# A change to a kernel

A Trainium2 kernel in raw Bass. Each change is traced through the code before it is run; then its result is given, and at the end why.

## The inputs

From the reference program:

~~~python
D_MODEL = 1024
BATCH = 1
SEQ = 512
DEPTH = 2
A_WIDTH = 512
A_GROUPS = 8
A_CHUNK = 128
B_HEADS = 8
B_NOPE = 64
B_ROPE = 32
B_VDIM = 64
B_QK = B_NOPE + B_ROPE
B_Q_LORA = 384
B_KV_LORA = 256
Q_BLOCK = 128
ROPE_BASE = 10000.0
C_HEADS = 8
C_DK = 64
C_DV = 64
C_CONV = 4
C_CHUNK = 64
C_QKV = C_HEADS * (2 * C_DK + C_DV)
C_Z = C_HEADS * C_DV
N_BRANCH = 3
BRANCH_WIDTH = 512
D_FF = 4 * D_MODEL
EPS = 1e-6
SPLIT_SIZES = (A_WIDTH, A_WIDTH, B_Q_LORA, B_KV_LORA, B_ROPE, C_QKV, C_Z, C_HEADS, C_HEADS, N_BRANCH * D_MODEL)
D_IN = 2 * A_WIDTH + B_Q_LORA + B_KV_LORA + B_ROPE + C_QKV + C_Z + 2 * C_HEADS + N_BRANCH * D_MODEL
kernel_name = "hybrid_gated_gmlp_mla_deltanet"
_drawn_inputs = setup_inputs
def setup_inputs(seed: int = 0) -> dict:
    key = jax.random.key(seed)
    ks = jax.random.split(key, 24)
    f32 = jnp.float32
    def nrm(k, shape, scale):
        return jax.random.normal(k, shape, f32) * scale
    def gain(k, shape):
        return 1.0 + 0.02 * jax.random.normal(k, shape, f32)
    x = jax.random.normal(ks[0], (BATCH, SEQ, D_MODEL), f32)
    offset = jax.random.randint(ks[1], (BATCH, 1), 0, 4096, dtype=jnp.int32)
    positions = offset + jnp.arange(SEQ, dtype=jnp.int32)[None, :]
    dt = jnp.exp(jax.random.uniform(ks[15], (DEPTH, C_HEADS), f32) * (jnp.log(0.1) - jnp.log(0.001)) + jnp.log(0.001))
    return {
        "x": x,
        "positions": positions,
        "norm1_g": gain(ks[2], (DEPTH, D_MODEL)),
        "w_in": nrm(ks[3], (DEPTH, D_MODEL, D_IN), D_MODEL ** -0.5),
        "sgu_norm_g": gain(ks[4], (DEPTH, A_WIDTH)),
        "w_spatial": nrm(ks[5], (DEPTH, A_GROUPS, A_CHUNK, A_CHUNK), A_CHUNK ** -0.5),
        "b_spatial": gain(ks[6], (DEPTH, A_GROUPS, A_CHUNK)),
        "q_lat_norm_g": gain(ks[7], (DEPTH, B_Q_LORA)),
        "w_q_up": nrm(ks[8], (DEPTH, B_Q_LORA, B_HEADS * B_QK), B_Q_LORA ** -0.5),
        "kv_lat_norm_g": gain(ks[9], (DEPTH, B_KV_LORA)),
        "w_kv_up": nrm(ks[10], (DEPTH, B_KV_LORA, B_HEADS * (B_NOPE + B_VDIM)), B_KV_LORA ** -0.5),
        "q_norm_g": gain(ks[11], (DEPTH, B_QK)),
        "k_norm_g": gain(ks[12], (DEPTH, B_QK)),
        "conv_w": nrm(ks[13], (DEPTH, C_CONV, C_QKV), C_CONV ** -0.5),
        "a_log": jnp.log(jax.random.uniform(ks[14], (DEPTH, C_HEADS), f32, 1.0, 16.0)),
        "dt_bias": dt + jnp.log(-jnp.expm1(-dt)),
        "o_norm_g": gain(ks[16], (DEPTH, C_DV)),
        "w_branch": nrm(ks[17], (DEPTH, N_BRANCH, BRANCH_WIDTH, D_MODEL), BRANCH_WIDTH ** -0.5),
        "w_out": nrm(ks[18], (DEPTH, D_MODEL, D_MODEL), D_MODEL ** -0.5),
        "norm2_g": gain(ks[19], (DEPTH, D_MODEL)),
        "w_ff1": nrm(ks[20], (DEPTH, D_MODEL, D_FF), D_MODEL ** -0.5),
        "w_ff2": nrm(ks[21], (DEPTH, D_FF, D_MODEL), D_FF ** -0.5),
    }
def setup_inputs(seed=0):
    import zlib
    import numpy as np
    out = dict(_drawn_inputs(seed))
    spreads = {}
    factors = {'norm1_g': 2.69,
     'sgu_norm_g': 8.0,
     'b_spatial': 6.48,
     'q_lat_norm_g': 8.0,
     'kv_lat_norm_g': 8.0,
     'q_norm_g': 8.0,
     'k_norm_g': 8.0,
     'o_norm_g': 6.561}
    for name, (base, spread) in spreads.items():
        noise = np.random.default_rng([zlib.crc32(name.encode()), seed]).standard_normal(out[name].shape)
        drawn = base * np.exp(spread * noise) if base else spread * noise
        out[name] = __import__('jax').numpy.asarray(drawn.astype(out[name].dtype))
    for name, factor in factors.items():
        out[name] = (out[name] * factor).astype(out[name].dtype)
    return out
~~~

## The kernel

This version passes the check below. Parts that the changes do not touch are left out, as marked.

~~~python
from contextlib import ExitStack
import numpy as np
import concourse.bass as bass
from concourse import mybir
F32 = mybir.dt.float32
F32R = mybir.dt.float32r
I32 = mybir.dt.int32
BF16 = mybir.dt.bfloat16
ALU = mybir.AluOpType
ACT = mybir.ActivationFunctionType
AX = mybir.AxisListType
P = 128
DEPTH = 2
SEQ = 512
D = 1024
TT = SEQ // P
KD = D // P
A_WIDTH, A_GROUPS = 512, 8
HEADS = 8
PAIRS = HEADS // 2
# ... lines 21 to 23 left out
CHUNK, CDIM = 64, 64
CHUNKS = SEQ // CHUNK
# ... lines 26 to 42 left out
def chains(step):
    return [(par, step - par) for par in range(2) if 0 <= step - par < CHUNKS]
TILES = (
    [("misc", 0)]
    + [("k", j) for j in range(4)] + [("q", j) for j in range(4)] + [("v", j) for j in range(4)]
    + [("lat", j) for j in range(5)] + [("z", j) for j in range(4)] + [("av", j) for j in range(3)]
    + [("gate2", d) for d in range(KD)] + [("av", 3)]
    + [("au", j) for j in range(4)] + [("gate1", d) for d in range(KD)]
    + [("gate0", d) for d in range(KD)]
)
TILE_NO = {t: n for n, t in enumerate(TILES)}
def unit_order():
    order = []
    for t in TILES:
        if t == ("av", 3):
            order += [("kvup", c) for c in range(2)]
        order.append(t)
        if t == ("av", 3):
# ... lines 61 to 69 left out
U = len(UNITS)
UCOLS = 1024
RAW, RING = 2, 4
FF0 = UNIT_NO[("ff1", 0)]
assert U % RING == 0 and FF0 % RING == 0
CST = {}
_at = 0
for _name, _n in (("ident", P), ("incl", P), ("ind", PAIRS * 8), ("block", P), ("ones", P), ("causal", P), ("tril", P),
                  ("freq", ROPE // 2), ("pair", PAIRS * P), ("sel", HEADS * P), ("strict", P), ("level", 6 * P), ("reset", SEQ)):
    CST[_name] = (_at, _at + _n)
    _at += _n
# ... lines 81 to 87 stand in the diff
                  ("qg", ROPE), ("kg", ROPE), ("qgt", 1), ("kgt", 1), ("alog", 1), ("dt", 1), ("bsp", P), ("wsp", A_GROUPS * P)):
    PRM[_name] = (_at, _at + _n)
    _at += _n
NPRM = _at
ROUND = 1.5 * 2.0 ** 23
TWO_PI = (6.28125, 8117 * 2.0 ** -22, 2 * np.pi - 6.28125 - 8117 * 2.0 ** -22)
ROPE_STEPS = 16
class Steps:
    def __init__(self):
        self.n = 0
    def next(self):
        self.n += 1
        return self.n
class PerLayer:
    unit_split = U; unit_done = U
    x_stored = 16; prm_loaded = 16; x_loaded = 16
    h_lo = 16; x_copied = 16; sq_ready = 16; acc_step = 14; stat_summed = 2; rl_done = 2; rstd_ready = 2
    act_tile = 12; csq_ready = 8; csq_summed = 8
    soft_abs = 1; soft_ln = 1; soft_done = 1; decay_rows = 1; g_turned = 1; g_token = 1; cum_done = 1; ln_done = 1; egl_done = 1
    weights_done = 1; rows_split = 1; a_turned = 1; c_turned = 1; b_turned = 1; a_rows = 1; c_rows = 1; bsplit_ready = 1; token_done = 1
    expo_done = 8; decay_done = 8; gram_done = 8; gated_done = 8; k_turned = 4; v_turned = 4; tok_scaled = 8
# ... lines 109 to 115 stand in the diff
    lsq_ready = 5; lsq_step = 5; lln_done = 2; linv_ready = 2; lat_val = 5; lat_hi = 5; lat_lo = 5; kr_turned = 1; kr_copied = 1; kr_placed = 1
    up_done = 12; up_copied = 16; rope_tables = 1; qkss_ready = 2; qk_root = 2; qkr_ready = 2; qk_scaled = 1; rope_first = 3; rope_second = 3; rope_high = 3; qk_ready = 3; qk_turned = 8
    qk_copied_a = 6; qk_copied_v = 2
    score_done = 32; row_max = 32; max_done = 32; prob_done = 32; pT_done = 32; pT_copied = 32; pv_done = 16
    pinv_ready = 4; inv_spread = 4; inv_copied = 4; ob_ready = 4
    av_ready = 4; asq_ready = 4; asq_step = 4; ainv_ready = 1; au_ready = 4; av_scaled = 4; av_turned = 4; vtok_ready = 4
    wsp_masked = 1; wsp_turned = 2; wsp_copied = 2; sv_done = 4
    sums_full = 30; x_added = 40; relu_done = 32; f_hi = 32; f_lo = 32; fsq_step = 32
    bank_read = 27
def hybrid_trunk(nc, stream, params, x, positions, constants, out):
    with ExitStack() as ctx:
        def sb(name, shape, dt=F32):
            return ctx.enter_context(nc.sbuf_tensor(name, shape, dt))
        def sem(name):
            return ctx.enter_context(nc.semaphore(name))
        identb, causalb = sb("identb", [P, P], BF16), sb("causalb", [P, P], BF16)
        krope, trig = sb("krope", [P, TT, ROPE]), sb("trig", [P, 2, TT, ROPE // 2])
        sb("front", [P, (FRONT - 1536) // 4])
        hHi, hLo = sb("hHi", [P, KD, SEQ], F32R), sb("hLo", [P, KD, SEQ], F32R)
# ... lines 135 to 138 left out
        headr, pairr = sb("headr", [P, HEADS, P], F32R), sb("pairr", [P, 2, PAIRS, P], F32R)
# ... lines 140 to 143 left out
        eglb, expa = sb("eglb", [P, PAIRS, CHUNKS + 1]), sb("expa", [HEADS, 1])
# ... lines 145 to 150 left out
        sb("back", [P, BACK // 4])
        def at(kib, name, shape, dt=F32):
# ... lines 153 to 157 left out
        selin = at(32, "selin", [STACK, (PAIRS + HEADS) * P])
        xT, merged = at(0, "xT", [P, KD, SEQ]), at(16, "merged", [P, KD, SEQ])
# ... lines 160 to 164 left out
        kqT, vT = at(0, "kqT", [P, 2, PAIRS, SEQ]), at(16, "vT", [P, PAIRS, SEQ])
# ... lines 166 to 171 left out
        kqe = at(24, "kqe", [P, PAIRS, TT, 2, 2, CHUNK])
# ... lines 173 to 176 left out
        r, vnew = at(56, "r", [P, PAIRS, 64]), at(58, "vnew", [P, 2, PAIRS, 64])
        state, sdec = at(88, "state", [P, PAIRS, 64]), at(90, "sdec", [P, PAIRS, 64])
# ... lines 179 to 196 left out
        ps = ctx.enter_context(nc.psum_tensor("ps", [P, 8, 512], F32))
# ... lines 198 to 214 left out
        acc_step, stat_summed, rl_done, rstd_ready = sem("acc_step"), sem("stat_summed"), sem("rl_done"), sem("rstd_ready")
        act_tile, csq_ready, csq_summed = sem("act_tile"), sem("csq_ready"), sem("csq_summed")
        soft_abs, soft_ln, soft_done, cum_done = sem("soft_abs"), sem("soft_ln"), sem("soft_done"), sem("cum_done")
        decay_rows, g_turned, g_token, ln_done = sem("decay_rows"), sem("g_turned"), sem("g_token"), sem("ln_done")
        egl_done, weights_done, rows_split = sem("egl_done"), sem("weights_done"), sem("rows_split")
        a_turned, c_turned, b_turned = sem("a_turned"), sem("c_turned"), sem("b_turned")
        a_rows, c_rows, bsplit_ready, token_done = sem("a_rows"), sem("c_rows"), sem("bsplit_ready"), sem("token_done")
        expo_done, decay_done, gram_done, gated_done = sem("expo_done"), sem("decay_done"), sem("gram_done"), sem("gated_done")
        k_turned, v_turned, tok_scaled = sem("k_turned"), sem("v_turned"), sem("tok_scaled")
        qk_bcast, qk_exp, kqe_done = sem("qk_bcast"), sem("qk_exp"), sem("kqe_done")
        lanes_in, lanes_zero, lanes_set = sem("lanes_in"), sem("lanes_zero"), sem("lanes_set")
# ... lines 226 to 232 stand in the diff
        on_done, o_token_turned = sem("on_done"), sem("o_token_turned")
        z_scaled, gate_scaled = sem("z_scaled"), sem("gate_scaled")
        z_ready, oval_ready, bval_ready = sem("z_ready"), sem("oval_ready"), sem("bval_ready")
        b_hi, b_lo = sem("b_hi"), sem("b_lo")
        y_read, m_ready, m_hi, m_lo = sem("y_read"), sem("m_ready"), sem("m_hi"), sem("m_lo")
        lsq_ready, lsq_step, linv_ready, lat_val = sem("lsq_ready"), sem("lsq_step"), sem("linv_ready"), sem("lat_val")
        lln_done = sem("lln_done")
        lat_hi, lat_lo, kr_turned, kr_copied = sem("lat_hi"), sem("lat_lo"), sem("kr_turned"), sem("kr_copied")
        kr_placed = sem("kr_placed")
        rope_tables, qk_scaled, row_max_done = sem("rope_tables"), sem("qk_scaled"), sem("row_max_done")
        rope_first, rope_high, rope_second = sem("rope_first"), sem("rope_high"), sem("rope_second")
# ... lines 244 to 257 left out
        vector_step, scalar_step = sem("vector_step"), sem("scalar_step")
        bank_read = [sem(f"bank_read{bank}") for bank in range(2)]
        per = PerLayer
# ... lines 261 to 304 left out
        def _(pe):
            pe.wait_ge(ident_in, 16)
            for layer in range(DEPTH):
                mm = nc.tensor.matmul
                def S(n):
                    return ps[:, 2 + n]
                def passes(o, l, lc, r, rc, start, stop):
                    (lh, ll), (rh, rl) = l, r
                    mm(o, lh[lc], rh[rc], start=start, stop=False)
                    mm(o, lh[lc], rl[rc], start=False, stop=False)
                    return mm(o, ll[lc], rh[rc], start=False, stop=stop)
                def turn_x():
                    for d in range(KD):
# ... lines 318 to 326 left out
                def sum_stream(norm):
                    pe.wait_ge(acc_step, 7 * norm + 7)
                    pe.wait_ge(tables_in, 64)
                    mm(S(2), c("ones"), acc[:], start=True, stop=True).then_inc(stat_summed, 1)
# ... lines 331 to 357 left out
                def project(tile, steps=range(KD)):
                    n, u = TILE_NO[tile], UNIT_NO[tile]
                    if steps[0] == 0:
                        if n >= 2:
                            pe.wait_ge(bank_read[n % 2], layer * per.bank_read + n // 2)
                        pe.wait_ge(unit_split, layer * per.unit_split + u + 1)
                    slot = u % RING
                    for k in steps:
                        if n == 0:
                            pe.wait_ge(h_lo, layer * per.h_lo + k + 1)
                        last = passes(bank_of(n), (wHi, wLo), np.s_[:, slot, k * P:(k + 1) * P], (hHi, hLo), np.s_[:, k], k == 0, k == KD - 1)
                    if steps[-1] == KD - 1:
                        last.then_inc(unit_done, 1)
                def sum_squares(i):
                    pe.wait_ge(csq_ready, layer * per.csq_ready + i + 1)
                    for t in range(TT):
                        at = (i // 4 * TT + t) * HEADS + 2 * (i % 4)
                        last = mm(S(0)[:, at:at + 2], csq[:, i % 2, t * P:(t + 1) * P], c("ind", i % 4, 8)[:, 2 * (i % 4):2 * (i % 4) + 2],
# ... lines 376 to 383 left out
                def cumulate():
                    pe.wait_ge(g_token, layer * per.g_token + 1)
                    pe.wait_ge(tri_done, 1)
                    mm(S(2)[:, 0:32], tri[:], gtok[:, :, 0:HEADS], start=True, stop=True)
                    mm(S(2)[:, 32:64], c("block"), gtok[:, :, 0:HEADS], start=True, stop=True)
                    for par in range(2):
                        last = mm(S(1)[64 * par:64 * par + 64, 256:288], c("ones")[:, 0:64], gone[:, :, :, par::2], start=True, stop=True)
# ... lines 391 to 397 left out
                def exponents(tt, par):
                    m = 2 * tt + par
                    e = S(4 + par)
# ... lines 401 to 406 left out
                    mm(e, identr[:], inclr[:].unsqueeze(1).broadcast_to([P, 8, CHUNK]), start=True, stop=False)
                    mm(e, bsplit[:, tt * P:(tt + 1) * P], headr[:, par::2, 0:CHUNK].unsqueeze(2).broadcast_to([P, PAIRS, 2, CHUNK]),
                       start=False, stop=False)
                    for j in range(PAIRS):
                        last = mm(e[:, j * P:(j + 1) * P], headr[:, 2 * j + par], rowsr[:, tt], start=False, stop=j == 3)
                    last.then_inc(expo_done, 1)
                def gram(tt):
# ... lines 414 to 417 left out
                    for j in range(PAIRS):
                        for par in range(2):
                            half = np.s_[64 * par:64 * par + 64]
                            for ch in range(2):
                                ts = np.s_[tt * P + 64 * ch:tt * P + 64 * ch + 64]
                                last = mm(S(par)[64 * ch:64 * ch + 64, j * P:(j + 1) * P], kqT[half, 0, j, ts], kqT[half, :, j, ts],
                                          start=True, stop=True)
                    last.then_inc(gram_done, 2)
                def prep(tt):
# ... lines 427 to 434 left out
                    for j in range(PAIRS):
                        last = nc.tensor.transpose(S(pair)[:, j * P:(j + 1) * P], kqT[:, 0, j, ts], ident)
                    last.then_inc(k_turned, 1)
                    for j in range(PAIRS):
                        last = nc.tensor.transpose(S(pair + 1)[:, j * P:(j + 1) * P], vT[:, j, ts], ident)
                    last.then_inc(v_turned, 1)
                def spread_rows(n):
# ... lines 442 to 445 left out
                    mm(S(2 + n % 2), pairr[:, n % 2, n // 2], rowsr[:].rearrange("p t k s -> p (t k s)"), start=True, stop=True
# ... lines 447 to 457 left out
                def lower_products():
                    pe.wait_ge(inv_placed, layer * per.inv_placed + 1)
                    pe.wait_ge(linv_ready, layer * per.linv_ready + 2)
                    pe.wait_ge(kr_copied, layer * per.kr_copied + 1)
                    for hf in range(2):
                        for n in range(16):
                            g = 16 * hf + n
                            tt, h = divmod(g, HEADS)
                            for ch in range(2):
                                last = mm(S(2 + 2 * hf + ch)[64 * ch + 32:64 * ch + 64, 32 * n:32 * n + 32],
                                          gated[64 * ch:64 * ch + 32, tt, 0, h, 32:64], upper[64 * ch:64 * ch + 32, g], start=True, stop=True)
                        last.then_inc(lower_done, 2)
                        project(("z", 3), range(4 * hf, 4 * hf + 4))
# ... lines 471 to 476 stand in the diff
                            tt, h = divmod(g, HEADS)
                            for ch in range(2):
# ... lines 479 to 485 stand in the diff
                    cs = lambda par: np.s_[64 * par:64 * par + 64]
                    if step == 0:
# ... lines 488 to 507 stand in the diff
                            h = 2 * j + par
# ... lines 509 to 522 stand in the diff
                                    h = 2 * j + par
# ... lines 524 to 533 stand in the diff
                            hs = np.s_[64 * (m % 2):64 * (m % 2) + 64]
                            last = mm(S(step % 2)[hs, j * 64:j * 64 + 64], gated[hs, m // 2, 1, 2 * j + par], vnew[hs, step % 2, j],
                                      start=m == 0 and j == 0, stop=j == PAIRS - 1, skip_group_check=True)
                    last.then_inc(o_done, 1)
                def turn_delta_output(tt):
                    pe.wait_ge(on_done, layer * per.on_done + tt + 1)
                    if tt >= 2:
                        pe.wait_ge(oval_ready, layer * per.oval_ready + tt - 1)
                    for j in range(PAIRS):
                        last = nc.tensor.transpose(S(4 + tt % 2)[:, j * P:(j + 1) * P], o_tm[:, tt, j * P:(j + 1) * P], ident)
                    last.then_inc(o_token_turned, 1)
                def branch_out(br, first, beside=None):
                    for d2 in range(4):
                        if d2 == 0 and first == 0:
                            project((f"gate{br}", 0), range(0, 2))
                            turn_delta_output(2)
                            project((f"gate{br}", 0), range(2, 6))
                            turn_delta_output(3)
                            project((f"gate{br}", 0), range(6, KD))
                        else:
                            project((f"gate{br}", 2 * d2))
                        if d2 == 0 and first == 1:
                            sum_av()
                        project((f"gate{br}", 2 * d2 + 1))
# ... lines 558 to 572 left out
                if layer == 0:
                    turn_x()
                    for k in range(6):
                        project(("misc", 0), range(k, k + 1))
                        project(("k", 0), range(k, k + 1))
                    sum_stream(0)
                    project(("misc", 0), range(6, KD))
                    project(("k", 0), range(6, KD))
                else:
                    project(("misc", 0))
                    sum_stream(2 * layer)
                for i in range(12):
                    if i or layer:
                        project((("k", "q", "v")[i // 4], i % 4))
# ... lines 587 to 600 left out
                for j in range(5):
                    if j == 1:
                        project(("lat", 1), range(0, 2))
                        prep(0)
                        project(("lat", 1), range(2, KD))
                    else:
                        project(("lat", j))
                    if 1 <= j < 4:
                        prep(j)
                project(("z", 0))
# ... lines 611 to 614 left out
                for j in range(5):
                    pe.wait_ge(lsq_ready, layer * per.lsq_ready + j + 1)
                    last = mm(S(2 if j < 3 else 3), c("ones"), lsq[:, j % 2], start=j in (0, 3), stop=j in (2, 4))
                    last.then_inc(lsq_step, 1)
                project(("z", 1))
                project(("z", 2))
                lower_products()
                corner_products()
                for step in range(CHUNKS + 1):
                    recur(step)
                turn_delta_output(1)
                project(("av", 2))
# ... lines 627 to 670 left out
                project(("av", 3))
# ... lines 672 to 676 left out
                def scores(n):
# ... lines 678 to 682 left out
                    mm(bank[:, 0:w], qhT[0:QK, h, i * P:w], khT[0:QK, h, 0:w], start=True, stop=False)
                    mm(bank[:, i * P:w], identb[:], causalb[:], start=False, stop=True).then_inc(score_done, 1)
# ... lines 685 to 693 left out
                def weigh_pair(pair):
# ... lines 695 to 698 left out
                    for kb in range(i + 1):
                        for par in range(2):
                            h = 2 * j + par
                            last = mm(S(4 + i % 2)[64 * par:64 * par + 64, j * P:(j + 1) * P], vtm[:, kb, h * 64:h * 64 + 64],
                                      probT[:, (2 * pair + par) % 4, kb * P:(kb + 1) * P], start=kb == 0, stop=kb == i, skip_group_check=True)
                    last.then_inc(pv_done, 1)
                def spread_sums(i):
# ... lines 706 to 708 left out
                    for h in range(HEADS):
                        last = mm(output_bank(i)[64 * (h % 2):64 * (h % 2) + 64, h // 2 * P:(h // 2 + 1) * P],
                                  pinv[:, i % 2, h:h + 1].broadcast_to([P, 64]), ident, start=True, stop=True)
                    last.then_inc(inv_spread, 1)
                for n in range(32 + 2):
                    if n < 32:
# ... lines 715 to 717 left out
                        project(("au", n // 8), range(n % 8, n % 8 + 1))
# ... lines 719 to 725 left out
                def sum_av():
                    for j in range(4):
                        pe.wait_ge(asq_ready, layer * per.asq_ready + j + 1)
                        mm(S(0), c("ones"), asq[:, j % 2], start=j == 0, stop=j == 3).then_inc(asq_step, 1)
# ... lines 730 to 744 left out
                def mix_tokens(j):
# ... lines 746 to 749 left out
                    mm(o, pairr[:, 0, j], biasr[:].unsqueeze(1).broadcast_to([P, TT, P]), start=True, stop=False,
                       skip_group_check=True)
                    for t in range(TT):
                        for par in range(2):
                            g = 2 * j + par
                            last = mm(o[64 * par:64 * par + 64, t * P:(t + 1) * P], vtok[:, t, g * 64:g * 64 + 64], wspT[:, g],
                                      start=False, stop=t == 3, skip_group_check=True)
# ... lines 757 to 769 left out
                for q in range(4):
                    b = q % 2
                    for f in range(8):
# ... lines 773 to 778 left out
                        for k in range(KD):
                            if n == 0:
                                pe.wait_ge(h_lo, layer * per.h_lo + 8 + k + 1)
                            last = passes(bank_of(f), (wHi, wLo), np.s_[:, slot, k * P:(k + 1) * P], (hHi, hLo), np.s_[:, k], k == 0, k == KD - 1)
# ... lines 783 to 795 left out
                if layer == DEPTH - 1:
                    for d in range(4, KD):
                        turn_out(d)
        @block.scalar
        def _(act):
            act.dma_start(cst[:, 0:P], constants[:, 0:P]).then_inc(ident_in, 16)
            act.dma_start(prm[:, 0:PRM["bsp"][0]], params[0][:, 0:PRM["bsp"][0]]).then_inc(prm_loaded, 16)
            nc.scalar.preload_act_table(ACT.Ln)
            def stream_high(norm, ready, count):
# ... lines 805 to 810 left out
                for d in range(KD):
# ... lines 812 to 816 left out
                square(KD - 1)
# ... lines 818 to 830 left out
            for ch in range(2):
                rows = np.s_[64 * ch:64 * ch + STACK]
                nc.scalar.copy(pairr[rows, ch].rearrange("p j n -> p (j n)"), selin[:, 0:PAIRS * P])
                nc.scalar.copy(headr[rows, :, 64 * ch:64 * ch + 64], selin[:, PAIRS * P:].rearrange("p (h n) -> p h n", h=HEADS)[:, :, 0:64])
# ... lines 835 to 838 left out
            steps = Steps()
            for layer in range(DEPTH):
                f = nc.scalar.activation
                def S(n):
                    return ps[:, 2 + n]
                def inverse_root(o, i, scale):
                    f(o, i, ACT.Ln, bias=epsb[0:o.shape[0]], scale=scale).then_inc(scalar_step, 1)
                    act.wait_ge(scalar_step, steps.next())
                    return f(o, o, ACT.Exp, scale=-0.5)
                def branch_gates(br, first, after=None):
                    gate = sg if first else sg2
                    for d in range(KD):
# ... lines 851 to 885 left out
                for i in range(9):
                    if i == 1:
                        act.wait_ge(soft_abs, layer * per.soft_abs + 1)
                        f(arow[0:STACK], arow[0:STACK], ACT.Exp, scale=-1.0).then_inc(scalar_step, 1)
                        act.wait_ge(scalar_step, steps.next())
                        f(expa[:], p("alog", parts=HEADS), ACT.Exp)
                        f(arow[0:STACK], arow[0:STACK], ACT.Ln, bias=1.0).then_inc(soft_ln, 1)
                    if i == 8:
# ... lines 894 to 898 left out
                        for par in range(2):
                            rows = np.s_[64 * par:64 * par + 64]
                            ins = f(eglb[rows, :, par:par + CHUNKS].rearrange("p j (t c) -> p c t j", c=2),
# ... lines 902 to 954 left out
                for hf in range(2):
                    for ch in range(2):
                        act.wait_ge(lower_done, layer * per.lower_done + 2 * hf + ch + 1)
                        rows = np.s_[64 * ch + 32:64 * ch + 64]
                        f(lower[rows, 16 * hf:16 * hf + 16].rearrange("p n s -> p (n s)"), S(2 + 2 * hf + ch)[rows], ACT.Copy, scale=-1.0
                          ).then_inc(lower_copied, 1)
                    if hf == 0:
                        take_z(2)
                for hf in range(2):
                    for ch in range(2):
                        rows = np.s_[64 * ch:64 * ch + 32]
                        act.wait_ge(corner_done, layer * per.corner_done + 2 * hf + ch + 1)
                        nc.scalar.copy(gated[rows, 2 * hf:2 * hf + 2, 0, :, 32:64],
                                       S((4 + 2 * hf + ch) % 6)[rows].rearrange("p (t h s) -> p t h s", t=2, h=HEADS)).then_inc(corner_placed, 1)
                        if hf == 0 and ch == 0:
                            take_z(3)
                def square_o(tt):
                    act.wait_ge(o_copied, layer * per.o_copied + 2 * tt + 3)
                    if tt >= 2:
                        act.wait_ge(osum_ready, layer * per.osum_ready + tt - 1)
                    f(osq[:, tt % 2], o_tm[:, tt], ACT.Square).then_inc(osq_ready, 1)
                def root_o(tt):
                    act.wait_ge(osum_ready, layer * per.osum_ready + tt + 1)
                    f(ostat[:, tt], ostat[:, tt], ACT.Sqrt, bias=epsb[:], scale=1.0 / VDIM).then_inc(o_root, 1)
                def copy_output(step):
                    act.wait_ge(o_done, layer * per.o_done + step + 1)
                    for par, m in chains(step):
                        rows = np.s_[64 * (m % 2):64 * (m % 2) + 64]
                        ins = nc.scalar.copy(o_tm[rows, m // 2].rearrange("p (j q v) -> p j q v", j=PAIRS, q=2)[:, :, par],
                                             S(step % 2)[rows, 0:256].rearrange("p (j v) -> p j v", j=PAIRS))
# ... lines 985 to 1000 stand in the diff
                nc.scalar.copy(bHi[early], oval[early]).then_inc(b_hi, 1)
                act.wait_ge(oval_ready, layer * per.oval_ready + 4)
                nc.scalar.copy(bHi[final], oval[final]).then_inc(b_hi, 1)
                def latent_high(j):
                    if j < 5:
                        act.wait_ge(lat_val, layer * per.lat_val + j + 1)
                        nc.scalar.copy(latHi[:, j], ltmp[:, j % 2]).then_inc(lat_hi, 1)
                branch_gates(2, 0, latent_high)
                def heads_scale(n, order):
                    act.wait_ge(qkss_ready, layer * per.qkss_ready + order + 1)
                    f(headstat[:, n], headstat[:, n], ACT.Sqrt, bias=epsb[:] if n else epsqk[:], scale=1.0 / QK if n else 1.0).then_inc(qk_root, 1)
                act.wait_ge(y_read, layer * per.y_read + 8)
                nc.scalar.preload_act_table(ACT.Sqrt)
# ... lines 1014 to 1044 left out
                nc.scalar.preload_act_table(ACT.Exp)
# ... lines 1046 to 1074 left out
                for j in range(4):
                    tile = TILE_NO[("av", j)]
# ... lines 1077 to 1117 left out
                else:
                    for d in range(KD):
# ... lines 1120 to 1129 left out
        def _(dve):
            turns, steps = Steps(), Steps()
# ... lines 1132 to 1144 left out
            def stream_low(norm, full, done):
# ... lines 1146 to 1156 left out
                for d in range(KD):
# ... lines 1158 to 1164 left out
                low(KD - 1)
                accumulate(KD - 2)
                accumulate(KD - 1)
            def zero_rows():
# ... lines 1169 to 1171 left out
                nc.vector.memset(gone[:], 0.0).then_inc(vector_step, 1)
                dve.wait_ge(vector_step, steps.next())
            def rotation_angles(n):
                if n == 0:
                    dve.wait_ge(tables_in, 64)
                    nc.vector.tensor_copy(posf[:], posi[:]).then_inc(rope_step, 1)
                    dve.wait_ge(rope_step, turns.next())
# ... lines 1179 to 1182 left out
                dve.wait_ge(rope_step, turns.next())
                nc.vector.tensor_scalar(cyc, ang[n], float(1 / (2 * np.pi)), 0.25 * n, ALU.mult, ALU.add).then_inc(rope_step, 1)
                dve.wait_ge(rope_step, turns.next())
                nc.vector.tensor_scalar(cyc, cyc, ROUND, -ROUND, ALU.add, ALU.add).then_inc(rope_step, 1)
                dve.wait_ge(rope_step, turns.next())
                for part in TWO_PI:
                    nc.vector.scalar_tensor_tensor(ang[n], cyc, -part, ang[n], ALU.mult, ALU.add).then_inc(rope_step, 1)
                    dve.wait_ge(rope_step, turns.next())
                if n:
                    nc.vector.tensor_scalar(ang[n], ang[n], float(np.pi / 2), None, ALU.add).then_inc(rope_step, 1)
                    dve.wait_ge(rope_step, turns.next())
                nc.vector.tensor_scalar(trig[:, n], ang[n], 3.1415925, -3.1415925, ALU.min, ALU.max).then_inc(rope_step, 1)
                dve.wait_ge(rope_step, turns.next())
# ... lines 1196 to 1200 left out
            for layer in range(DEPTH):
                tt_, ts_, stt = nc.vector.tensor_tensor, nc.vector.tensor_scalar, nc.vector.scalar_tensor_tensor
                def S(n):
                    return ps[:, 2 + n]
# ... lines 1205 to 1209 left out
                def branch_merge(br, first, after=None, finished=None):
                    gate = sg if first else sg2
                    for d in range(KD):
# ... lines 1213 to 1240 left out
                stt(xrow[0:STACK], b0[0:STACK], sgn[:], rstdT[0:STACK], ALU.mult, ALU.mult).then_inc(vector_step, 1)
                rows = np.s_[MISC_ROPE:MISC_ROPE + ROPE]
                tt_(krT[:], b0[rows], rstdT[rows], ALU.mult).then_inc(bank_read[TILE_NO[("misc", 0)] % 2], 1)
                dve.wait_ge(vector_step, steps.next())
                ts_(xrow[0:HEADS], xrow[0:HEADS], p("dt", parts=HEADS), None, ALU.add).then_inc(vector_step, 1)
                dve.wait_ge(vector_step, steps.next())
                def conv(i):
# ... lines 1248 to 1250 left out
                    scaled(src, (name, j)).then_inc(vector_step, 1)
                    dve.wait_ge(vector_step, steps.next())
                    if i >= 2:
                        dve.wait_ge(act_tile, layer * per.act_tile + i - 1)
                    ts_(dst, src, p("conv", w0 + 3), None, ALU.mult).then_inc(vector_step, 1)
                    dve.wait_ge(vector_step, steps.next())
                    for back in range(1, CONV):
                        ins = stt(dst[:, back:], src[:, 0:SEQ - back], p("conv", w0 + 3 - back), dst[:, back:], ALU.mult, ALU.add)
                        if back < CONV - 1:
                            ins.then_inc(vector_step, 1)
                            dve.wait_ge(vector_step, steps.next())
# ... lines 1262 to 1265 left out
                def gate_chunk(tt):
                    split_kinds = lambda t: t.rearrange("p (j k s) -> p k j s", j=PAIRS, k=2)
                    dve.wait_ge(gram_done, layer * per.gram_done + 2 * tt + 2)
                    for par in range(2):
                        dve.wait_ge(decay_done, layer * per.decay_done + 2 * tt + par + 1)
                        tt_(gated[:, tt, :, par::2], split_kinds(S(par)), split_kinds(decay[:, par]), ALU.mult).then_inc(gated_done, 1)
                    for m in (2 * tt, 2 * tt + 1):
                        scale_pair(m)
                def scale_pair(m):
                    ch, j = m % 2, m // 2
                    dve.wait_ge(qk_exp, layer * per.qk_exp + m + 1)
                    tt_(kqe[:, j, :, ch].transpose([0, 2, 1, 3]), kqT[:, :, j].rearrange("p k (t c s) -> p k t c s", t=TT, c=2)[:, :, :, ch],
# ... lines 1278 to 1302 left out
                stt(abc[:, 0], lnkq[:, 0], -0.5, gsum, ALU.mult, ALU.add).then_inc(vector_step, 1)
                dve.wait_ge(vector_step, steps.next())
                tt_(late[:], abc[:, 2], glast, ALU.add).then_inc(weights_done, 1)
                tt_(abc[:, 0], abc[:, 0], gtok[:, :, LOW:STACK], ALU.add).then_inc(vector_step, 1)
                dve.wait_ge(vector_step, steps.next())
                nc.vector.tensor_copy(absplit[:, :, :, 0:HEADS], abc[:]).then_inc(vector_step, 1)
                dve.wait_ge(vector_step, steps.next())
# ... lines 1310 to 1332 left out
                def scale_z(j):
                    scaled(bank_of(TILE_NO[("z", j)]), ("z", j)).then_inc(z_scaled, 1)
# ... lines 1335 to 1350 left out
                for k in range(31):
# ... lines 1352 to 1364 left out
                        token_rows(3)
                        take_lat(4)
                    if k == 22:
                        scale_z(0)
                for g in (0, 2):
                    rows = np.s_[32 * g:32 * g + 32]
                    ins = nc.vector.transpose(upper[rows].transpose([0, 2, 1]), xt[rows])
                ins.then_inc(inv_placed, 1)
                scale_z(1)
                for g in (1, 3, 0, 2):
                    rows = np.s_[32 * g:32 * g + 32]
# ... lines 1376 to 1384 stand in the diff
                    nc.vector.reduce_sum(ostat[:, tt], by_head(osq[:, tt % 2]), AX.X).then_inc(osum_ready, 1)
                def scale_o(tt):
                    dve.wait_ge(o_root, layer * per.o_root + tt + 1)
                    nc.vector.reciprocal(ostat[:, tt], ostat[:, tt]).then_inc(oinv_ready, 1)
                    dve.wait_ge(oinv_ready, layer * per.oinv_ready + tt + 1)
                    tt_(by_head(o_tm[:, tt]), by_head(o_tm[:, tt]), ostat[:, tt].unsqueeze(2).broadcast_to([P, HEADS, 64]), ALU.mult).then_inc(on_done, 1)
                def gate_o(tt):
                    dve.wait_ge(o_token_turned, layer * per.o_token_turned + tt + 1)
                    ts = np.s_[:, :, tt * P:(tt + 1) * P]
                    stt(oval[ts], S(4 + tt % 2).rearrange("p (j n) -> p j n", j=PAIRS), p("onorm", 0), szz[ts], ALU.mult, ALU.mult).then_inc(oval_ready, 1)
                def split_o(part, done):
# ... lines 1396 to 1402 stand in the diff
                        dve.wait_ge(ws_done, layer * per.ws_done + step)
                        for par, m in chains(step):
                            if m:
                                hs = np.s_[64 * (m % 2):64 * (m % 2) + 64]
                                ins = tt_(r[hs], rhsv[hs, m // 2].rearrange("p (j q v) -> p j q v", j=PAIRS, q=2)[:, :, par],
                                          by_pair(S(2)[hs, 0:256]), ALU.subtract)
                        ins.then_inc(r_ready, 1)
# ... lines 1410 to 1417 stand in the diff
                        gate_o(0)
                    else:
                        dve.wait_ge(supd_done, layer * per.supd_done + step + 1)
                        if step:
                            rows = np.s_[64:128] if step == CHUNKS - 1 else np.s_[0:128]
                            dve.wait_ge(sdec_done, layer * per.sdec_done + step)
                            tt_(state[rows], sdec[rows], by_pair(S(3)[rows, 0:256]), ALU.add).then_inc(state_done, 1)
                        else:
                            nc.vector.tensor_copy(state[0:64], by_pair(S(3)[0:64, 0:256])).then_inc(state_done, 1)
                take(avT[:, 1], ("av", 1))
                scale_o(2)
                gate_o(1)
                sum_o(3)
                take(avT[:, 2], ("av", 2))
# ... lines 1432 to 1482 left out
                tt_(square, krope[:], krope[:], ALU.mult).then_inc(vector_step, 1)
                dve.wait_ge(vector_step, steps.next())
                nc.vector.reduce_sum(krsum[:], square, AX.X).then_inc(vector_step, 1)
# ... lines 1486 to 1488 left out
                ins.then_inc(vector_step, 1)
                steps.next()
                dve.wait_ge(vector_step, steps.next())
# ... lines 1492 to 1501 left out
                take(avT[:, 3], ("av", 3))
# ... lines 1503 to 1564 left out
                nc.vector.memset(biasr[:].bitcast(F32), 0.0).then_inc(vector_step, 1)
                dve.wait_ge(vector_step, steps.next())
                nc.vector.tensor_copy(biasr[0:HEADS], p("bsp", parts=HEADS)).then_inc(vector_step, 1)
                dve.wait_ge(vector_step, steps.next())
# ... lines 1569 to 1590 left out
                for q in range(4):
# ... lines 1592 to 1610 left out
                    else:
                        for d in range(KD):
                            sums_ready(d, full, done)
                            tt_(xT[:, d], xT[:, d], sums_bank(d), ALU.add).then_inc(x_added, 1)
def shape_constants():
# ... lines 1616 to 1620 left out
    same = (i // CHUNK) == (m // CHUNK)
# ... lines 1622 to 1629 left out
    j = np.arange(PAIRS)[None, :, None]
# ... lines 1631 to 1641 left out
def lay_out_weights(w_in, w_q_up, w_kv_up, w_branch, w_out, w_ff1, w_ff2):
    stream = np.zeros((DEPTH * U, P, UCOLS), np.float32)
    at_col = {"q": C_Q, "k": C_K, "v": C_V, "z": C_Z, "lat": Q_LAT, "av": A_V, "au": A_U}
    def tiles(w, k0, nk, c0, n):
        return w[k0 * P:(k0 + nk) * P, c0:c0 + n].reshape(nk, P, n).transpose(1, 0, 2)
    for l in range(DEPTH):
        for u, (kind, i) in enumerate(UNITS):
            dst = stream[l * U + u]
            if kind == "misc":
                v = dst.reshape(P, KD, P)
                v[:, :, MISC_ROPE:MISC_ROPE + ROPE] = tiles(w_in[l], 0, KD, K_ROPE, ROPE)
                v[:, :, MISC_B:MISC_B + HEADS] = tiles(w_in[l], 0, KD, C_B, HEADS)
                v[:, :, MISC_A:MISC_A + HEADS] = tiles(w_in[l], 0, KD, C_A, HEADS)
                continue
            if kind in at_col:
                t = tiles(w_in[l], 0, KD, at_col[kind] + i * P, P)
            elif kind.startswith("gate"):
                t = tiles(w_in[l], 0, KD, GATES + int(kind[4]) * D + i * P, P)
# ... lines 1660 to 1667 left out
            elif kind == "ff1":
                t = tiles(w_ff1[l], 0, KD, i * P, P)
# ... lines 1670 to 1681 left out
        columns = lambda v: v.reshape(-1, P).T
# ... lines 1683 to 1717 left out
~~~

## The check

Each version is built for the chip and then run in the instruction-level simulator with its race detector on. The run must end, and the outputs must be finite and agree with the reference within bounds. A version can fail by a data race, a semaphore race, a deadlock, NaN or inf, wrong values, a read of memory that it has not written, or a refusal by the build. The simulator fills memory that was never written with NaN and refuses most reads of bytes that still belong to an earlier tile. The race detector takes semaphore waits and drains, with what follows from them, as order. Queue order serves between TensorE's matmuls and transposes, except in the row-tile case below; on another engine it does not order a compute instruction's write after an earlier compute instruction's read, whatever the distance. It also counts as data races, when nothing orders them, two engines on one PSUM bank and 32-partition quadrant, reads included; two matmuls from different row tiles of one tiling mode into one bank and quadrant; and two Pool instructions in which different Q7 cores both read or both write the same 16 partitions, the cores being counted from each operand's start partition. A wait on an engine's compute instruction covers its earlier compute instructions. Most reads of SBUF or PSUM bytes last written under another tensor's name are refused, padding included.

## Change 1, to the kernel above

~~~diff
--- before.py
+++ after.py
@@ -81,7 +81,7 @@
 NCST = _at
 NCST_F32 = CST["pair"][0]
 LOW, STACK = 32, 32 + HEADS
-FRONT, BACK = 1920, 320
+FRONT, BACK = 1920, 304
 PRM = {}
 _at = 0
 for _name, _n in (("g1", KD), ("g2", KD), ("sgu", 4), ("qlat", 3), ("kvlat", 2), ("onorm", 1), ("conv", 12 * CONV),
@@ -109,7 +109,7 @@
     qk_bcast = 8; qk_exp = 8; kqe_done = 8
     lanes_in = 1; lanes_zero = 1; lanes_set = 1; inv_step = 62; inv_placed = 3
     lower_done = 4; lower_copied = 4; corner_done = 4; corner_placed = 4
-    state_zero = 1; ws_done = 8; r_ready = 8; tr_done = 9; vnew_done = 9; supd_done = 8; sdec_done = 7; state_done = 8; o_done = 9; o_copied = 9
+    query_done = 8; ws_done = 8; r_ready = 8; tr_done = 9; vnew_done = 9; supd_done = 8; sdec_done = 7; state_done = 8; o_done = 9; o_copied = 9
     osq_ready = 4; osum_ready = 4; o_root = 4; oinv_ready = 4; on_done = 4; o_token_turned = 4
     z_scaled = 4; z_ready = 4; oval_ready = 4; bval_ready = 4; b_hi = 10; b_lo = 10
     gate_scaled = 24; y_read = 24; m_ready = 8; m_hi = 8; m_lo = 8
@@ -226,7 +226,7 @@
         inv_step, inv_placed = sem("inv_step"), sem("inv_placed")
         lower_done, lower_copied, corner_done = sem("lower_done"), sem("lower_copied"), sem("corner_done")
         corner_placed = sem("corner_placed")
-        state_zero, ws_done, r_ready, tr_done = sem("state_zero"), sem("ws_done"), sem("r_ready"), sem("tr_done")
+        query_done, ws_done, r_ready, tr_done = sem("query_done"), sem("ws_done"), sem("r_ready"), sem("tr_done")
         vnew_done, supd_done, sdec_done, state_done = sem("vnew_done"), sem("supd_done"), sem("sdec_done"), sem("state_done")
         o_done, o_copied = sem("o_done"), sem("o_copied")
         osq_ready, osum_ready, o_root, oinv_ready = sem("osq_ready"), sem("osum_ready"), sem("o_root"), sem("oinv_ready")
@@ -471,6 +471,7 @@
                 def corner_products():
                     pe.wait_ge(inv_placed, layer * per.inv_placed + 3)
                     pe.wait_ge(lower_copied, layer * per.lower_copied + 4)
+                    project(("av", 0), range(0, 4))
                     for hf in range(2):
                         for n in range(16):
                             g = 16 * hf + n
@@ -479,7 +480,8 @@
                                 last = mm(S((4 + 2 * hf + ch) % 6)[64 * ch:64 * ch + 32, 32 * n:32 * n + 32],
                                           lower[64 * ch + 32:64 * ch + 64, g], gated[64 * ch + 32:64 * ch + 64, tt, 0, h, 32:64], start=True, stop=True)
                         last.then_inc(corner_done, 2)
-                        project(("av", 0), range(4 * hf, 4 * hf + 4))
+                        if hf == 0:
+                            project(("av", 0), range(4, KD))
                 def recur(step):
                     both = chains(step)
                     hs = lambda m: np.s_[64 * (m % 2):64 * (m % 2) + 64]
@@ -488,20 +490,15 @@
                         pe.wait_ge(corner_placed, layer * per.corner_placed + 2)
                     else:
                         pe.wait_ge(state_done, layer * per.state_done + step)
-                        if step == 1:
-                            pe.wait_ge(corner_placed, layer * per.corner_placed + 4)
-                        else:
-                            pe.wait_ge(o_copied, layer * per.o_copied + step - 1)
                         for j in range(PAIRS):
                             for par, m in both:
                                 if m:
                                     last = mm(S(2)[hs(m), j * 64:j * 64 + 64], kqe[cs(par), j, m // 2, m % 2, 0], state[cs(par), j], start=True, stop=True)
                         last.then_inc(ws_done, 1)
-                        for j in range(PAIRS):
-                            for par, m in both:
-                                if m:
-                                    mm(S(step % 2)[hs(m), j * 64:j * 64 + 64], kqe[cs(par), j, m // 2, m % 2, 1], state[cs(par), j],
-                                       start=j == 0, stop=False, skip_group_check=True)
+                        if step < CHUNKS:
+                            project(("av", 1), range(step, step + 1))
+                        else:
+                            turn_delta_output(0)
                         pe.wait_ge(r_ready, layer * per.r_ready + step)
                     for j in range(PAIRS):
                         for par, m in both:
@@ -509,14 +506,21 @@
                             last = mm(S(2)[hs(m), 256 + j * 64:256 + j * 64 + 64], gated[hs(m), m // 2, 0, h],
                                       r[hs(m), j] if m else rhsv[hs(m), 0, h * 64:h * 64 + 64], start=True, stop=True)
                     last.then_inc(tr_done, 1)
+                    if step == 0:
+                        project(("av", 1), range(0, 1))
+                    if step == 1:
+                        pe.wait_ge(corner_placed, layer * per.corner_placed + 4)
+                    if step >= 2:
+                        pe.wait_ge(o_copied, layer * per.o_copied + step - 1)
+                    for j in range(PAIRS):
+                        for par, m in both:
+                            if m:
+                                last = mm(S(step % 2)[hs(m), j * 64:j * 64 + 64], kqe[cs(par), j, m // 2, m % 2, 1], state[cs(par), j],
+                                          start=j == 0, stop=False, skip_group_check=True)
                     if step:
-                        chunk_output(step - 1)
-                    else:
-                        project(("av", 1), range(0, 1))
+                        last.then_inc(query_done, 1)
                     pe.wait_ge(vnew_done, layer * per.vnew_done + step + 1)
-                    if step == CHUNKS:
-                        chunk_output(step)
-                    else:
+                    if step < CHUNKS:
                         for j in range(PAIRS):
                             for par, m in both:
                                 if m < CHUNKS - 1:
@@ -524,10 +528,11 @@
                                     last = mm(S(3)[cs(par), j * 64:j * 64 + 64], kend[hs(m), m // 2, h * 64:h * 64 + 64], vnew[hs(m), step % 2, j],
                                               start=True, stop=True)
                         last.then_inc(supd_done, 1)
-                        if step < CHUNKS - 1:
-                            project(("av", 1), range(step + 1, step + 2))
-                        else:
-                            turn_delta_output(0)
+                    if step == 0:
+                        pe.wait_ge(corner_placed, layer * per.corner_placed + 4)
+                    else:
+                        pe.wait_ge(query_done, layer * per.query_done + step)
+                    chunk_output(step)
                 def chunk_output(step):
                     for j in range(PAIRS):
                         for par, m in chains(step):
@@ -985,16 +990,14 @@
                     ins.then_inc(o_copied, 1)
                     if step and step % 2 == 0:
                         square_o(step // 2 - 1)
+                nc.scalar.preload_act_table(ACT.Sqrt)
                 for step in range(CHUNKS + 1):
                     rows = np.s_[0:64] if step == 0 else np.s_[64:128] if step == CHUNKS else np.s_[0:128]
                     act.wait_ge(tr_done, layer * per.tr_done + step + 1)
                     nc.scalar.copy(vnew[rows, step % 2].rearrange("p j v -> p (j v)"), S(2)[rows, 256:512]).then_inc(vnew_done, 1)
-                    if step in (5, 7):
-                        root_o((step - 5) // 2)
-                    if step:
-                        copy_output(step - 1)
-                root_o(2)
-                copy_output(CHUNKS)
+                    if step in (4, 6, 8):
+                        root_o((step - 4) // 2)
+                    copy_output(step)
                 root_o(3)
                 early, final = np.s_[:, :, 0:3 * P], np.s_[:, :, 3 * P:]
                 act.wait_ge(oval_ready, layer * per.oval_ready + 3)
@@ -1376,9 +1379,11 @@
                     ins = nc.vector.transpose(heads_of(g, 0).rearrange("p t h s -> p s t h"), xt[rows].transpose([0, 2, 1]))
                     if g % 2 == 0:
                         ins.then_inc(inv_placed, 1)
-                scale_z(2)
+                    if g == 3:
+                        scale_z(2)
                 scale_z(3)
-                nc.vector.memset(state[64:128], 0.0).then_inc(state_zero, 1)
+                nc.vector.memset(state[64:128], 0.0).then_inc(vector_step, 1)
+                dve.wait_ge(vector_step, steps.next())
                 take(avT[:, 0], ("av", 0))
                 def sum_o(tt):
                     dve.wait_ge(osq_ready, layer * per.osq_ready + tt + 1)
@@ -1396,7 +1401,6 @@
                     dve.wait_ge(b_hi, layer * per.b_hi + done)
                     tt_(bLo[part], oval[part], bHi[part].bitcast(F32), ALU.subtract).then_inc(b_lo, 1)
                 dve.wait_ge(z_ready, layer * per.z_ready + 4)
-                dve.wait_ge(state_zero, layer * per.state_zero + 1)
                 by_pair = lambda t: t.rearrange("p (j v) -> p j v", j=PAIRS)
                 for step in range(CHUNKS + 1):
                     if step:
@@ -1410,8 +1414,8 @@
                     if 0 < step < CHUNKS:
                         dve.wait_ge(state_done, layer * per.state_done + step)
                         tt_(sdec[:], state[:], eglb[:, :, step:step + 1].broadcast_to([P, PAIRS, 64]), ALU.mult).then_inc(sdec_done, 1)
-                    if step in (4, 6, 8):
-                        sum_o((step - 4) // 2)
+                    if step in (3, 5, 7):
+                        sum_o((step - 3) // 2)
                     if step in (6, 8):
                         scale_o((step - 6) // 2)
                     if step == CHUNKS:
~~~

### Trace

1. The hunks, in order.
- `BACK` 320 to 304: the pad `back` loses 16 bytes.
- `state_zero` is replaced by `query_done` (8 a layer).
- `corner_products`: `project(("av", 0), range(0, 4))` moves before the corner matmuls, and k 4..7 go between hf 0 and hf 1.
- `recur`: the query matmuls into `S(step % 2)` move behind `tr_done`. The waits `corner_placed + 4` and `o_copied + step - 1` move with them. `("av", 1)` slices and `turn_delta_output(0)` move to just after `ws_done`. `chunk_output(step)` now runs in its own step.
- ScalarE: a Sqrt preload; `root_o` at steps 4, 6, 8; `copy_output(step)` in its own step.
- VectorE: `scale_z(2)` moves to after g == 3; the state memset is closed by `vector_step`; `sum_o` at steps 3, 5, 7.

2. VectorE `sum_o(0)` at step 3. It waits `osq_ready >= 1`. `square_o(0)` is called from `copy_output` under `step and step % 2 == 0`, so first at step 2, with tt = 0. It waits `o_copied >= 2*0 + 3 = 3`. That count is given by `copy_output(0)`, `(1)` and `(2)`, all issued earlier on ScalarE. `copy_output(2)` waits `o_done >= 3`, given by `chunk_output(2)` at the end of TensorE step 2.

3. Does TensorE step 2 need anything from VectorE step 3? It waits `state_done >= 2` (VectorE step 1), `r_ready >= 2` (VectorE step 2), `o_copied >= 1`, `vnew_done >= 3` (ScalarE step 2, behind `tr_done >= 3`) and `query_done >= 2`. None of these comes from VectorE step 3. After `sum_o(0)`, VectorE step 3 waits `supd_done >= 4`, which TensorE step 3 gives after `vnew_done >= 4`. ScalarE reaches that copy directly after `square_o(0)`. No cycle forms. Steps 5 and 7 repeat the pattern with `o_done >= 5` and `>= 7`.

4. `root_o(0)` at ScalarE step 4 waits `osum_ready >= 1`, given in VectorE step 3, which depends on nothing later than ScalarE step 2. `square_o(2)` at step 6 waits `osum_ready >= 1`, and `square_o(3)` at step 8 waits `osum_ready >= 2` (VectorE step 5). Both are met. `root_o(2)` at step 8 needs `osum_ready >= 3` from VectorE step 7. `root_o(3)` follows `sum_o(3)`, which VectorE reaches after `scale_o(2)` (`o_root >= 3`, step 8) and `gate_o(1)`. That chain ends.

5. `turn_delta_output(0)` now sits in TensorE step 8, after `ws_done` and before `r_ready >= 8`. It waits `on_done >= 1`, from `scale_o(0)` at VectorE step 6, which needs `o_root >= 1` (ScalarE step 4). It reads `o_tm[:, 0]` after that and writes S(4). The corner copies out of S(4) are covered by `corner_placed + 4`, waited in step 0. `gate_o(0)` at VectorE step 8 waits `o_token_turned >= 1`, given after `ws_done >= 8`, and `r_ready` 8 is issued before it.

6. Counts. `query_done` rises under `if step:`, steps 1..8, giving 8. At step 1 the pair is (0,1),(1,0), so m = 1 sets `last`; at step 8 it is (1,7). `o_done` rises once per step 0..8, giving 9; `o_copied` 9. `supd_done` rises for steps 0..7, giving 8; at step 7 only (1,6) passes `m < 7`. The `("av", 1)` slices are k = 0 at step 0 and k = 1..7 at steps 1..7, so `unit_done` rises once. `steps.next()` runs in source order, so the added `vector_step` pair stays consistent.

7. Banks S(0) and S(1). The corner banks are `(4 + 2*hf + ch) % 6` = 4, 5, 0, 1. ScalarE reads S(0)[0:32] and S(1)[64:96] for increments 3 and 4. `chunk_output(0)` writes S(0)[0:64] behind `corner_placed + 4`. The step 1 query writes S(1)[64:128] behind the same count. At step 2 the query writes S(0) after `o_copied >= 1`, the copy of step 0; at step 8, `o_copied >= 7` covers the copy of step 6. Each `copy_output(s)` runs on the other bank from step s+1's writes.

8. Row tiles in S(step % 2). At step 2, (0,2) uses rows `cs(0)` = 0:64 into output 0:64, and (1,1) uses rows 64:128 into 64:128. At step 3, (0,3) has query rows 0:64 into output 64:128, while `chunk_output` uses rows `hs` = 64:128 into that same output. Those are different row tiles on one bank and quadrant. The Trainium skill, "PSUM — Partial Sum Buffer", says software must order such writes. `pe.wait_ge(query_done, ... + step)` does so. Against the bank's previous use two steps back, `o_copied` follows `o_done`.

9. Accumulation bits. The query uses `start=j == 0` per half, so j = 0 clears the bank's bits in its two quadrants, and j = 1..3 overwrite fresh columns. `chunk_output` uses `start=m == 0 and j == 0`. At step 1, (1,0) starts on partitions 0:64 while (0,1) adds on 64:128: separate quadrants. The supd matmuls between them go to S(3). The sums match the former arithmetic.

10. S(2). The ws matmul of step s writes columns 0:256 behind `state_done >= s`, which follows `supd_done`, which follows `vnew_done >= s`; ScalarE's read is finished. The tr matmul waits `r_ready`, which follows `ws_done`, so both the VectorE read and the row-tile change are ordered. ScalarE's copy follows `tr_done`. At step 1, `r_ready` rises on the m = 1 instruction.

11. `gated` and `corner_placed`. The step 1 tr matmul now runs with only `+ 2` from step 0's top, but `+ 4` was already waited before `chunk_output(0)`, so tt 2 and 3 are placed.

12. `state` and `vnew`. The query of step s reads `state` before the supd matmuls of step s; VectorE rewrites it behind `supd_done >= s + 1`, and a wait on that instruction covers earlier TensorE ones. `vnew[:, s % 2]` is rewritten behind `tr_done` of step s, which follows `chunk_output(s - 2)`. The memset of `state[64:128]` completes at the `vector_step` wait, before any `state_done`.

13. Moved projections. `project(("av", 0), range(0, 4))` waits `bank_read` for the tile two back, `("z", 2)`, n = 20 for 22. `scale_z(2)` now precedes the last two `inv_placed` increments. It reads that bank after ("z", 2) was projected, and that projection comes before `lower_products`. `take_z(2)` sits in ScalarE's lower loop, before `lower_copied + 4`. `("av", 1)` at step 0 waits on the z3 bank; `take_z(3)` comes after the first corner copy, before `corner_placed + 2`. The bodies of `take_z`, `take` and `scaled` are left out. `project` lay between hf 0 and hf 1 as before; all four corner banks differ, and S(4), S(5) rows 0:32 and 64:96 differ in quadrant from the lower products' rows 32:64 and 96:128.

14. `osq[:, 0]` is rewritten at ScalarE step 6 behind `osum_ready >= 1`. `o_tm` rows are written once per (m, par); `square_o(tt)` waits for steps up to 2tt + 2, which hold chunk 2tt + 1 of par 1. The preload sits between Copy work and Square, and copy is listed as filler in every set in the Trainium skill, "ScalarE: Activation LUTs". How `BACK` enters the addresses lies in lines left out.

15. Weighing. No cycle, count mismatch or unordered access shows in the printed lines. The riskiest new access is `chunk_output(step)` writing S(step % 2) from another row tile just after the query matmuls; `pe.wait_ge(query_done, layer * per.query_done + step)` closes it. The open item is the `BACK` layout. The forecast is a pass.

Verdict before the run: it passes the check (chance of passing: 80 in 100).

### Result

The version passed the check.

## Why change 1 passed

A near version failed with a data race:

~~~text
PsumBankConflict: PSUM bank conflict (core 0): PE WRITE(ps) and the earlier PE WRITE(ps) both use PSUM bank 3, partitions 64-95, and nothing orders them: the earlier instruction is PE instruction #960 and engine PE is only synchronized with PE instructions through #956. PSUM collision: two Tensor Engine matmuls from different row tiles (stationary operands at SBUF partitions 0 and 64, tiling mode 64x64) write the same PSUM bank quadrant (partitions 64-127 and 64-127) without ordering. The PE array runs different row tiles of one tiling mode concurrently; on trn2 this is NRT error 1004 (PSUM_COLLISION) at 4 or more fp32 columns per matmul and silently wrong sums at 1-2 columns.
[cut]
~~~

From that version to this one (the hunks that bear on the fault; 2 others are left out):

~~~diff
--- before.py
+++ after.py
@@ -110,5 +110,5 @@
     lanes_in = 1; lanes_zero = 1; lanes_set = 1; inv_step = 62; inv_placed = 3
     lower_done = 4; lower_copied = 4; corner_done = 4; corner_placed = 4
-    state_zero = 1; ws_done = 8; r_ready = 8; tr_done = 9; vnew_done = 9; supd_done = 8; sdec_done = 7; state_done = 8; o_done = 9; o_copied = 9
+    query_done = 8; ws_done = 8; r_ready = 8; tr_done = 9; vnew_done = 9; supd_done = 8; sdec_done = 7; state_done = 8; o_done = 9; o_copied = 9
     osq_ready = 4; osum_ready = 4; o_root = 4; oinv_ready = 4; on_done = 4; o_token_turned = 4
     z_scaled = 4; z_ready = 4; oval_ready = 4; bval_ready = 4; b_hi = 10; b_lo = 10
@@ -227,5 +227,5 @@
         lower_done, lower_copied, corner_done = sem("lower_done"), sem("lower_copied"), sem("corner_done")
         corner_placed = sem("corner_placed")
-        state_zero, ws_done, r_ready, tr_done = sem("state_zero"), sem("ws_done"), sem("r_ready"), sem("tr_done")
+        query_done, ws_done, r_ready, tr_done = sem("query_done"), sem("ws_done"), sem("r_ready"), sem("tr_done")
         vnew_done, supd_done, sdec_done, state_done = sem("vnew_done"), sem("supd_done"), sem("sdec_done"), sem("state_done")
         o_done, o_copied = sem("o_done"), sem("o_copied")
@@ -516,6 +516,8 @@
                         for par, m in both:
                             if m:
-                                mm(S(step % 2)[hs(m), j * 64:j * 64 + 64], kqe[cs(par), j, m // 2, m % 2, 1], state[cs(par), j],
-                                   start=j == 0, stop=False, skip_group_check=True)
+                                last = mm(S(step % 2)[hs(m), j * 64:j * 64 + 64], kqe[cs(par), j, m // 2, m % 2, 1], state[cs(par), j],
+                                          start=j == 0, stop=False, skip_group_check=True)
+                    if step:
+                        last.then_inc(query_done, 1)
                     pe.wait_ge(vnew_done, layer * per.vnew_done + step + 1)
                     if step < CHUNKS:
@@ -529,4 +531,6 @@
                     if step == 0:
                         pe.wait_ge(corner_placed, layer * per.corner_placed + 4)
+                    else:
+                        pe.wait_ge(query_done, layer * per.query_done + step)
                     chunk_output(step)
                 def chunk_output(step):
~~~

The tightest place is `S(step % 2)` inside `recur`. The change puts `chunk_output(step)` in the same step as the query matmuls. At step 1 the query for (par 0, m 1) takes its stationary operand `kqe[cs(par), ...]` from partitions 0:64 and writes S(1)[64:128]. `chunk_output(1)` then writes the same region from `gated[hs, ...]` at partitions 64:128. S(1) is `ps[:, 3]`, which matches the message: bank 3, stationary operands at partitions 0 and 64, outputs 64-127. The message names only #960 and #956, so this pair is likely rather than named.

The rule comes from the check and the message. The Trainium skill, "PSUM — Partial Sum Buffer", agrees: different row tiles may not write one bank and quadrant together, and software must order them.

The near version ran the same matmuls with no such order. Its waits on `vnew_done` and `tr_done` reach only the tr matmuls, which are issued before the query. Before the change the query preceded the tr matmuls, so `vnew_done` covered it. This version adds `last.then_inc(query_done, 1)` on the last query matmul and `pe.wait_ge(query_done, layer * per.query_done + step)` before `chunk_output(step)`. Steps 1 to 8 give 8 increments, matching `query_done = 8`. A chip run was not run.

The trace in hindsight. Step 8 decided it: it found the row-tile change on `S(step % 2)` and closed it with the `query_done` wait. It worked step 3; the same pattern already stands at step 1, likely the near version's pair on bank 3. Step 13 rested on the left-out bodies of `take_z`, `take` and `scaled`, and on a guess that `take_z(3)` frees the z3 bank. Step 14 left the `BACK` layout to left-out lines. The pass settles both for the simulator only.

To carry over. When matmuls that write one PSUM bank are reordered, compare the stationary start partition of each writer to a shared bank and quadrant. Where they differ and the tiling mode is the same, check that a wait that follows from the earlier matmul's own increment, or from a later one's, or an explicit drain, still stands between them, since a wait on another engine may now cover only matmuls issued before it.
